# A change to a kernel

A Trainium2 kernel in Tile. Each change is traced through the code before it is run; then its result is given, and at the end why.

## The inputs

From the reference program:

~~~python
D_MODEL = 1024
BATCH = 1
SEQ = 2048
DEPTH = 1
MIX_WIDTH = D_MODEL
SB_WIDTH = D_MODEL // 2
SB_HEADS = 8
SB_HEAD_DIM = SB_WIDTH // SB_HEADS
POOL_WIDTH = MIX_WIDTH - SB_WIDTH
POOL_WINDOWS = (2, 4, 8, 16)
POOL_GROUPS = len(POOL_WINDOWS)
POOL_GROUP_DIM = POOL_WIDTH // POOL_GROUPS
IN_WIDTH = 3 * SB_WIDTH + POOL_WIDTH
D_FF = -(-8 * D_MODEL // (3 * 256)) * 256
Q_BLOCK = 128
N_MOD = 6
EPS = 1e-6
kernel_name = "hybrid_stickbreak_pool_block"
_drawn_inputs = setup_inputs
def setup_inputs(seed: int = 0) -> dict:
    key = jax.random.key(seed)
    ks = jax.random.split(key, 16)
    f32 = jnp.float32
    def nrm(k, shape, fan_in):
        return jax.random.normal(k, shape, f32) * fan_in ** -0.5
    def gain(k):
        return 1.0 + 0.05 * jax.random.normal(k, (DEPTH, D_MODEL), f32)
    return {
        "x": jax.random.normal(ks[0], (BATCH, SEQ, D_MODEL), f32),
        "c": jax.random.normal(ks[1], (BATCH, D_MODEL), f32),
        "w_cond": nrm(ks[2], (DEPTH, D_MODEL, N_MOD * D_MODEL), D_MODEL),
        "b_cond": 0.01 * jax.random.normal(ks[3], (DEPTH, N_MOD * D_MODEL), f32),
        "g_mix_pre": gain(ks[4]),
        "g_mix_post": gain(ks[5]),
        "w_in": nrm(ks[6], (DEPTH, D_MODEL, IN_WIDTH), D_MODEL),
        "w_pool": nrm(ks[7], (DEPTH, POOL_GROUPS, POOL_GROUP_DIM, POOL_GROUP_DIM), POOL_GROUP_DIM),
        "pool_scale": 1.0 + 0.1 * jax.random.normal(ks[8], (DEPTH, POOL_WIDTH), f32),
        "w_out": nrm(ks[9], (DEPTH, MIX_WIDTH, D_MODEL), MIX_WIDTH),
        "g_ffn_pre": gain(ks[10]),
        "g_ffn_post": gain(ks[11]),
        "w_gate": nrm(ks[12], (DEPTH, D_MODEL, D_FF), D_MODEL),
        "w_up": nrm(ks[13], (DEPTH, D_MODEL, D_FF), D_MODEL),
        "w_down": nrm(ks[14], (DEPTH, D_FF, D_MODEL), D_FF),
    }
def setup_inputs(seed=0):
    import zlib
    import numpy as np
    out = dict(_drawn_inputs(seed))
    spreads = {}
    factors = {'b_cond': 3.724}
    for name, (base, spread) in spreads.items():
        noise = np.random.default_rng([zlib.crc32(name.encode()), seed]).standard_normal(out[name].shape)
        drawn = base * np.exp(spread * noise) if base else spread * noise
        out[name] = __import__('jax').numpy.asarray(drawn.astype(out[name].dtype))
    for name, factor in factors.items():
        out[name] = (out[name] * factor).astype(out[name].dtype)
    return out
~~~

## The kernel

This version passes the check below.

~~~python
from contextlib import ExitStack
import concourse.bass as bass
import concourse.tile as tile
from concourse import mybir
from concourse.masks import make_identity
from concourse._compat import with_exitstack
F32 = mybir.dt.float32
F32R = mybir.dt.float32r
AF = mybir.ActivationFunctionType
ALU = mybir.AluOpType
ET = mybir.EngineType
PSUM = bass.MemoryType.PSUM
DRAM = bass.MemoryType.DRAM
P = 128
S = 2048
D = 1024
KC = D // P
HEADS = 8
DH = 64
SBW = 512
NG = 4
DFF = 2816
NF = DFF // P
TB = 512
NTB = S // TB
EPS = 1e-6
NEG = -1e30
SPILL = 12
PIECES = 8
OFF = 5
GAP = 3
class Item:
    def __init__(self, name, src, piece, lows, pre=(None, None), hooks=None, needs=None):
        self.name, self.src, self.piece, self.lows = name, src, piece, lows
        self.pre, self.hooks, self.needs = pre, hooks or {}, needs
        self.w32 = None
        self.w = [None, None]
        self.ready = [False, False]
@with_exitstack
def block_kernel(ctx, tc, x, c, w_cond, b_cond, g_mix_pre, g_mix_post, w_in, w_pool,
                 pool_scale, w_out, g_ffn_pre, g_ffn_post, w_gate, w_up, w_down, out):
    nc = tc.nc
    xf = x[0]
    of = out[0]
    w_cond, w_in, w_out = w_cond[0], w_in[0], w_out[0]
    w_gate, w_up, w_down = w_gate[0], w_up[0], w_down[0]
    w_pool = w_pool[0]
    def raw(ap):
        return ap.bitcast(F32)
    def split(hi, lo, src, low):
        nc.scalar.copy(hi, src)
        low.tensor_tensor(lo, src, raw(hi), ALU.subtract)
    def rows(w):
        return w.rearrange("(kc p) n -> p kc n", p=P)
    def mm3(ps, left, right, first, last):
        (lh, ll), (rh, rl) = left, right
        nc.tensor.matmul(ps, lh, rh, start=first, stop=False)
        nc.tensor.matmul(ps, lh, rl, start=False, stop=False)
        nc.tensor.matmul(ps, ll, rh, start=False, stop=last)
    def open_pool(stack, name, bufs=1, side=None):
        kw = {"side": side} if side else {}
        return stack.enter_context(tc.tile_pool(name=name, bufs=bufs, reuse_waits="tile", **kw))
    dram = ctx.enter_context(tc.tile_pool(name="dram", bufs=1, space=DRAM))
    def dt(name, shape):
        return dram.tile(shape, F32, tag=name, name=name)
    qd = [[dt(f"qd{i}_{tb}", [2, P, TB]) for tb in range(NTB)] for i in range(4)]
    kd = [[dt(f"kd{i}_{tb}", [2, P, TB]) for tb in range(NTB)] for i in range(4)]
    vd = [dt(f"vd{i}", [TB, HEADS, 2, DH]) for i in range(NTB)]
    mtd = [[dt(f"mtd{tb}_{k}", [P, TB]) for k in range(KC)] for tb in range(NTB)]
    x1d = [[dt(f"x1d{tb}_{t}", [P, D]) for t in range(4)] for tb in range(NTB)]
    gd = [[dt(f"gd{tb}_{f}", [P, TB]) for f in range(SPILL)] for tb in range(NTB)]
    gmd = dt("gmd", [P, D])
    gfd = dt("gfd", [P, D])
    order = ExitStack()
    order.enter_context(tc.manual_schedule(engines={ET.PE, ET.Activation, ET.DVE, ET.Pool}))
    psp = ctx.enter_context(tc.tile_pool(name="ps", bufs=1, space=PSUM, reuse_waits="tile"))
    const = ctx.enter_context(tc.tile_pool(name="const", bufs=1))
    wring = open_pool(ctx, "wring")
    rowp = open_pool(ctx, "rows")
    def psum(tag, bufs, name):
        return psp.tile([P, TB], F32, tag=tag, bufs=bufs, name=name)
    mm_ps = lambda name: psum("mm", 4, name)
    z_ps = lambda name: psum("z", 2, name)
    t_ps = lambda name: psum("wt", 1, name)
    av_ps = lambda name: psum("av", 1, name)
    ident = const.tile([P, P], F32, tag="ident", name="ident")
    make_identity(nc, ident)
    mhalf = const.tile([P, 1], F32, tag="mhalf", name="mhalf")
    nc.vector.memset(mhalf, -0.5)
    mods = {n: const.tile([P, KC], F32, tag=n, name=n) for n in ("am", "bm", "af", "bf")}
    ident_r = const.tile([P, P], F32R, tag="ident_r", name="ident_r")
    nc.vector.tensor_copy(ident_r, ident)
    ones = const.tile([P, P], F32, tag="ones", name="ones")
    nc.vector.memset(ones, 1.0)
    neg_r = const.tile([P, P], F32R, tag="neg_r", name="neg_r")
    rcnt = const.tile([P, 16], F32, tag="rcnt", name="rcnt")
    colv = const.tile([P, 68], F32, tag="colv", name="colv")
    cs = const.tile([P, KC], F32, tag="cs", name="cs")
    halo = [const.tile([P, 16], F32, tag=f"halo{g}", name=f"halo{g}") for g in range(NG)]
    pos = 0
    last_wt = -GAP
    urgent, side, slow = [], [], []
    passed = set()
    def run_side(force=False):
        nonlocal last_wt
        if not side:
            return False
        earliest, wt, op = side[0]
        if not force and (pos < earliest or (wt and pos - last_wt < GAP)):
            return False
        side.pop(0)
        if wt:
            last_wt = pos
        op()
        return True
    def do(op, wt=False, earliest=0):
        side.append((earliest, wt, op))
    def mark(name):
        do(lambda: passed.add(name))
    def require(name):
        while name not in passed:
            assert side, name
            run_side(True)
    def w_load(it):
        if it.w32 is None:
            it.w32 = wring.tile([P, KC * P], F32, tag="w32", bufs=3, name=f"{it.name}_32")
            nc.sync.dma_start(it.w32.rearrange("p (k n) -> p k n", k=it.src.shape[1]), it.src)
    def w_split(it, part):
        wh = wring.tile([P, TB], F32R, tag="wh", bufs=3, name=f"{it.name}_h{part}")
        wl = wring.tile([P, TB], F32R, tag="wl", bufs=3, name=f"{it.name}_l{part}")
        split(wh, wl, it.w32[:, part * TB:(part + 1) * TB], it.lows[part])
        it.w[part] = wh, wl
    items = []
    fp = {}
    def background():
        for n, it in enumerate(items):
            nxt = items[n + 1] if n + 1 < len(items) else None
            for a in (it, nxt):
                if a is not None and a.needs:
                    require(a.needs)
            if n + 3 < len(items):
                w_load(items[n + 3])
            for ff in range(2):
                if it.pre[ff] and not it.ready[ff]:
                    it.pre[ff]()
            for i in range(PIECES):
                for _ in range(2):
                    if urgent:
                        urgent.pop(0)()
                if nxt is not None:
                    if i in (1, 5):
                        w_split(nxt, i // 4)
                    if i in (2, 6) and nxt.pre[i // 4] and "pool" in fp:
                        nxt.pre[i // 4]()
                        nxt.ready[i // 4] = True
                it.piece(it, i)
                if i in it.hooks:
                    urgent.extend(it.hooks[i])
                yield
    bg = background()
    every = 12
    def piece():
        nonlocal pos
        if next(bg, 0) == 0:
            return False
        pos += 1
        if pos % 2 == 0 or len(side) > 6:
            run_side()
        if slow and pos % every == 0:
            slow.pop(0)()
        return True
    def rstd_of(pool, ss, name):
        v = pool.tile([P, 1], F32, tag="rs_v", bufs=2, name=f"{name}_v")
        nc.vector.tensor_scalar(v, ss, 1.0 / D, EPS, ALU.mult, ALU.add)
        r = pool.tile([P, 1], F32, tag="rs_r", bufs=2, name=f"{name}_r")
        nc.gpsimd.tensor_tensor(r, v, mhalf, ALU.pow)
        return r
    def prep(name, src, dst, a, b, earliest):
        state = {}
        def load(j):
            xt = rowp.tile([P, D], F32, tag="xt", bufs=2, name=f"{name}_xt{j}")
            nc.sync.dma_start(xt, src(j))
            state["xt", j] = xt
        def norm_a(j):
            xs = rowp.tile([P, D], F32, tag="xs", bufs=1, name=f"{name}_xs{j}")
            ss = rowp.tile([P, 1], F32, tag="ss", bufs=2, name=f"{name}_ss{j}")
            nc.scalar.activation(xs, state["xt", j], AF.Square, accum_out=ss)
            state["xs", j] = xs
            state["r", j] = rstd_of(rowp, ss, f"{name}{j}")
        def norm_b(j):
            nc.vector.tensor_scalar_mul(state["xs", j], state["xt", j], state["r", j])
        def turn(j, half):
            pt = t_ps(f"{name}_pt{j}_{half}")
            xs = state["xs", j]
            for i in range(4):
                kc = 4 * half + i
                nc.tensor.transpose(pt[:, i * P:(i + 1) * P], xs[:, kc * P:(kc + 1) * P], ident)
            state["pt"] = pt
        def modulate(j, half):
            pt = state["pt"]
            h32 = rowp.tile([P, 4, P], F32, tag="h32", bufs=2, name=f"{name}_h{j}_{half}")
            for i in range(4):
                kc = 4 * half + i
                if half:
                    nc.scalar.activation(h32[:, i, :], pt[:, i * P:(i + 1) * P], AF.Identity,
                                         bias=b[:, kc:kc + 1], scale=a[:, kc:kc + 1])
                else:
                    nc.vector.tensor_scalar(h32[:, i, :], pt[:, i * P:(i + 1) * P],
                                            a[:, kc:kc + 1], b[:, kc:kc + 1], ALU.mult, ALU.add)
            state["h32"] = h32
        def put(j, half):
            cols = slice(j * P, (j + 1) * P)
            ks = slice(4 * half, 4 * half + 4)
            split(dst[0][:, ks, cols], dst[1][:, ks, cols], state["h32"], (nc.gpsimd, nc.vector)[half])
        do(lambda: load(0), earliest=earliest)
        do(lambda: load(1))
        do(lambda: norm_a(0))
        do(lambda: norm_b(0))
        for j in range(4):
            do(lambda j=j: turn(j, 0), wt=True)
            do(lambda j=j: modulate(j, 0))
            def middle(j=j):
                put(j, 0)
                turn(j, 1)
            do(middle, wt=True)
            def later(j=j):
                modulate(j, 1)
                if j < 3:
                    norm_a(j + 1)
            do(later)
            def end(j=j):
                put(j, 1)
                if j < 3:
                    norm_b(j + 1)
                if j + 2 < 4:
                    load(j + 2)
            do(end)
        mark(name)
    pp = ExitStack()
    pj = open_pool(pp, "proj", side="right")
    pro = ExitStack()
    cond = open_pool(pro, "cond")
    neg32 = cond.tile([P, P], F32, tag="neg32", name="neg32")
    nc.gpsimd.memset(neg32, 0.0)
    nc.gpsimd.affine_select(out=neg32, in_=neg32, compare_op=ALU.is_gt, fill=NEG, base=0,
                            pattern=[[-1, P]], channel_multiplier=1)
    nc.vector.tensor_copy(neg_r, neg32)
    for j in range(16):
        nc.gpsimd.memset(rcnt[:, j:j + 1], 1.0 / (j + 1))
    for g in range(NG):
        nc.gpsimd.memset(halo[g], 0.0)
    c_sb = cond.tile([P, KC], F32, tag="c", name="c_sb")
    nc.sync.dma_start(c_sb, c[0].rearrange("(p kc) -> p kc", p=P))
    vrows = cond.tile([P, P], F32, tag="vrows", name="vrows")
    nc.sync.dma_start(vrows[0:48, :], b_cond[0].rearrange("(r q) -> r q", q=P))
    nc.sync.dma_start(vrows[48:56, :], g_mix_pre[0].rearrange("(r q) -> r q", q=P))
    nc.sync.dma_start(vrows[56:64, :], g_ffn_pre[0].rearrange("(r q) -> r q", q=P))
    nc.sync.dma_start(vrows[64:68, :], pool_scale[0].rearrange("(r q) -> r q", q=P))
    nc.scalar.activation(cs, c_sb, AF.Sigmoid)
    nc.vector.tensor_tensor(cs, cs, c_sb, ALU.mult)
    tv = t_ps("tv")
    nc.tensor.transpose(tv[:, 0:68], vrows[0:68, :], ident[0:68, 0:68])
    nc.vector.tensor_copy(colv, tv[:, 0:68])
    wc_rows = w_cond.rearrange("(p kc) n -> p kc n", p=P)
    def cond_load(pool, bufs, part, kc):
        wc = pool.tile([P, D], F32, tag="wc", bufs=bufs, name=f"wc{part}_{kc}")
        nc.sync.dma_start(wc, wc_rows[:, kc, part * D:(part + 1) * D])
        return wc
    def cond_step(acc, wc, kc):
        if kc == 0:
            nc.vector.tensor_scalar_mul(acc, wc, cs[:, 0:1])
        else:
            nc.vector.scalar_tensor_tensor(acc, wc, cs[:, kc:kc + 1], acc, ALU.mult, ALU.add)
    def column_part(acc, part, dst):
        ps = t_ps(f"cp{part}")
        for kc in range(KC):
            nc.tensor.matmul(ps[:, kc:kc + 1], acc[:, kc * P:(kc + 1) * P], ones[:, 0:1],
                             start=True, stop=True)
        nc.vector.tensor_tensor(dst, ps[:, 0:KC], colv[:, part * KC:(part + 1) * KC], ALU.add)
    def scale_part(acc, part, dst, g0):
        column_part(acc, part, dst)
        nc.vector.scalar_tensor_tensor(dst, dst, 1.0, colv[:, g0:g0 + KC], ALU.add, ALU.mult)
    def rest_of_cond():
        nonlocal last_wt
        for part, kind, dst, g0 in ((2, "gate", gmd, g_mix_post), (3, "column", mods["bf"], None),
                                    (4, "scale", mods["af"], 56), (5, "gate", gfd, g_ffn_post)):
            acc = pj.tile([P, D], F32, tag="acc", name=f"acc{part}")
            wc = cond_load(pj, 1, part, 0)
            for kc in range(KC):
                yield
                cond_step(acc, wc, kc)
                if kc + 1 < KC:
                    wc = cond_load(pj, 1, part, kc + 1)
            if kind == "gate":
                bg2 = [pj.tile([P, D], F32, tag="wc", bufs=1, name=f"gb{part}_0")]
                nc.sync.dma_start(bg2[0], b_cond[:, part * D:(part + 1) * D].to_broadcast((P, D)))
                yield
                for half in range(2):
                    cols = slice(half * TB, (half + 1) * TB)
                    ps = mm_ps(f"gp{part}_{half}")
                    nc.tensor.matmul(ps, ones, acc[:, cols], start=True, stop=True)
                    nc.vector.tensor_tensor(acc[:, cols], ps, bg2[0][:, cols], ALU.add)
                gb = pj.tile([P, D], F32, tag="wc", bufs=1, name=f"gb{part}_1")
                nc.sync.dma_start(gb, g0.to_broadcast((P, D)))
                yield
                nc.gpsimd.tensor_tensor(acc, acc, gb, ALU.mult)
                nc.sync.dma_start(dst, acc)
            else:
                yield
                (column_part if kind == "column" else scale_part)(acc, part, dst, *([g0] if g0 else []))
    base = {"q": 0, "k": SBW, "u": 3 * SBW}
    up = pj
    wp = [(pj.tile([P, P], F32R, tag=f"wph{g}", name=f"wph{g}"),
           pj.tile([P, P], F32R, tag=f"wpl{g}", name=f"wpl{g}")) for g in range(NG)]
    ht = [(pj.tile([P, KC, TB], F32R, tag="hth", bufs=2, name=f"hth{tb}"),
           pj.tile([P, KC, TB], F32R, tag="htl", bufs=2, name=f"htl{tb}")) for tb in range(2)]
    def new_ht(tb):
        while len(ht) <= tb:
            n = len(ht)
            ht.append((pj.tile([P, KC, TB], F32R, tag="hth", bufs=2, name=f"hth{n}"),
                       pj.tile([P, KC, TB], F32R, tag="htl", bufs=2, name=f"htl{n}")))
    def pair(src, name):
        eh = pj.tile([P, TB], F32R, tag="eh", bufs=2, name=f"{name}h")
        el = pj.tile([P, TB], F32R, tag="el", bufs=2, name=f"{name}l")
        split(eh, el, src, nc.vector)
        return eh, el
    def store_qk(ps, dst, name):
        for l, e in enumerate(pair(ps, name)):
            nc.sync.dma_start(dst[l], raw(e))
    def store_v(tb, j, ps):
        for l, e in enumerate(pair(ps, f"v{tb}_{j}")):
            nc.sync.dma_start(vd[tb][j * P:(j + 1) * P, :, l, :], raw(e).rearrange("p (h d) -> p h d", d=DH))
    def pool_ops(tb, ps, g):
        win = 2 << g
        st = {}
        def take():
            u = up.tile([P, 16 + TB], F32, tag="u", name=f"u{g}_{tb}")
            nc.scalar.copy(u[:, 16:], ps)
            nc.gpsimd.tensor_copy(u[:, 0:16], halo[g])
            nc.gpsimd.tensor_copy(halo[g], u[:, TB:TB + 16])
            st["u"] = st["prev"] = u
        def double(n):
            step = 1 << n
            ahead = 2 * step - 1
            cur = up.tile([P, 16 + TB], F32, tag=f"us{n % 2}", name=f"us{g}_{tb}_{n}")
            prev = st["prev"]
            nc.vector.tensor_tensor(cur[:, ahead:], prev[:, ahead:], prev[:, ahead - step:16 + TB - step], ALU.add)
            st["prev"] = cur
        def mean():
            u, prev = st["u"], st["prev"]
            m = up.tile([P, TB], F32, tag="um", name=f"um{g}_{tb}")
            nc.vector.scalar_tensor_tensor(m, prev[:, 16:], 1.0 / win, u[:, 16:], ALU.mult, ALU.subtract)
            if tb == 0:
                first = up.tile([P, 16], F32, tag="uf", name=f"uf{g}")
                nc.vector.tensor_tensor(first[:, 0:win], prev[:, 16:16 + win], rcnt[:, 0:win], ALU.mult)
                nc.vector.tensor_tensor(m[:, 0:win], first[:, 0:win], u[:, 16:16 + win], ALU.subtract)
            st["m"] = m
        def halves():
            st["m"] = pair(st["m"], f"um{g}_{tb}")
        def product():
            st["py"] = mm_ps(f"y{g}_{tb}")
            mm3(st["py"], wp[g], st["m"], True, True)
        def finish():
            y = up.tile([P, TB], F32, tag="um", name=f"uy{g}_{tb}")
            nc.vector.tensor_scalar_mul(y, st["py"], colv[:, 64 + g:65 + g])
            nc.sync.dma_start(mtd[tb][4 + g], y)
        return [take] + [lambda n=n: double(n) for n in range(g + 1)] + [mean, halves, product, finish]
    def chunk_item(name, src, lows, h, done, needs=None):
        state = {}
        def run(it, k):
            if k == 0:
                state["ps"] = mm_ps(name)
            wh, wl = it.w[k // 4]
            cols = slice((k % 4) * P, (k % 4 + 1) * P)
            hi, lo = h()
            mm3(state["ps"], (wh[:, cols], wl[:, cols]), (hi[:, k, :], lo[:, k, :]), k == 0, k == KC - 1)
        return Item(name, src, run, lows, hooks={KC - 1: [lambda: done(state["ps"])]}, needs=needs)
    def v_items(tb):
        pss = {}
        made = []
        for kp in range(4):
            def run(it, i, kp=kp):
                kk, t = i // 4, i % 4
                if kp == 0 and i < 4:
                    pss[t] = mm_ps(f"v{tb}_{t}")
                k = 2 * kp + kk
                hi, lo = ht[tb]
                cols = slice(t * P, (t + 1) * P)
                mm3(pss[t], (hi[:, k, cols], lo[:, k, cols]), it.w[kk], k == 0, k == KC - 1)
            hooks = {4 + t: [lambda t=t: store_v(tb, t, pss[t])] for t in range(4)} if kp == 3 else None
            made.append(Item(f"wv{tb}_{kp}", rows(w_in)[:, 2 * kp:2 * kp + 2, 2 * SBW:3 * SBW], run,
                             (nc.gpsimd, nc.gpsimd), hooks=hooks, needs=f"x{tb}"))
        return made
    def proj_items(tb):
        made = []
        for kind, m in [(kind, m) for m in range(4) for kind in "qk"] + [("u", g) for g in range(NG)]:
            n0 = base[kind] + m * P
            def done(ps, kind=kind, m=m):
                if kind == "u":
                    for op in pool_ops(tb, ps, m):
                        do(op)
                else:
                    store_qk(ps, (qd if kind == "q" else kd)[m][tb], f"{kind}{m}_{tb}")
            made.append(chunk_item(f"w{kind}{m}_{tb}", rows(w_in)[:, :, n0:n0 + P], (nc.gpsimd, nc.gpsimd),
                                   lambda: ht[tb], done, needs=f"x{tb}"))
        return made[:8] + v_items(tb) + made[8:]
    fst = ExitStack()
    def open_ffn():
        pool = open_pool(fst, "ffn", side="right")
        fp["pool"] = pool
        fp["h2"] = (pool.tile([P, KC, TB], F32R, tag="h2h", name="h2h0"),
                    pool.tile([P, KC, TB], F32R, tag="h2l", name="h2l0"))
    def row_items(kind, tb, nf, w, source, gates, xsrc, dst, needs=None):
        st = {}
        w_rows = w.rearrange("(f p) n -> p f n", p=P)
        def begin():
            pool = fp["pool"]
            st["ss"] = pool.tile([P, 4, 2], F32, tag="fss", bufs=2, name=f"ss{kind}{tb}")
            st["g"] = pool.tile([P, D], F32, tag="gmf", bufs=1, name=f"g{kind}{tb}")
            nc.sync.dma_start(st["g"], gates)
        def g_split(nh, f):
            pool = fp["pool"]
            src = source(f, nh)
            gh = pool.tile([P, TB], F32R, tag="gh", bufs=3, name=f"gh{kind}{tb}_{nh}_{f}")
            gl = pool.tile([P, TB], F32R, tag="gl", bufs=3, name=f"gl{kind}{tb}_{nh}_{f}")
            split(gh, gl, src, nc.vector)
            st[nh, f] = gh, gl
        def take(nh, t):
            y = fp["pool"].tile([P, TB], F32, tag="y", bufs=8, name=f"y{kind}{tb}_{nh}_{t}")
            if t % 2:
                nc.scalar.copy(y, st["ps", nh, t])
            else:
                nc.vector.tensor_copy(y, st["ps", nh, t])
            st["y", nh, t] = y
            do(lambda: squares(nh, t))
            if nh:
                do(lambda: root(t))
                do(lambda: scale(t))
                do(lambda: add(t))
        def squares(nh, t):
            junk = fp["pool"].tile([P, TB], F32, tag="s", bufs=2, name=f"j{kind}{tb}_{nh}_{t}")
            nc.scalar.activation(junk, st["y", nh, t], AF.Square, accum_out=st["ss"][:, t, nh:nh + 1])
            if nh and t < 2:
                load_x(t)
        def load_x(t):
            xt = rowp.tile([P, D], F32, tag="xt", bufs=2, name=f"xr{kind}{tb}_{t}")
            nc.sync.dma_start(xt, xsrc(t))
            st["x", t] = xt
        def root(t):
            ss = st["ss"]
            nc.vector.tensor_tensor(ss[:, t, 0:1], ss[:, t, 0:1], ss[:, t, 1:2], ALU.add)
            st["r", t] = rstd_of(rowp, ss[:, t, 0:1], f"r{kind}{tb}_{t}")
        def scale(t):
            for nh in range(2):
                y = st["y", nh, t]
                nc.vector.scalar_tensor_tensor(y, y, st["r", t], st["g"][:, nh * TB:(nh + 1) * TB], ALU.mult, ALU.mult)
        def add(t):
            for nh in range(2):
                y, cols = st["y", nh, t], slice(nh * TB, (nh + 1) * TB)
                nc.gpsimd.tensor_tensor(y, y, st["x", t][:, cols], ALU.add)
                nc.sync.dma_start(dst(t)[:, cols], y)
            if t + 2 < 4:
                load_x(t + 2)
        made = []
        for nh in range(2):
            for pr in range(nf // 2):
                def run(it, i, nh=nh, pr=pr):
                    if nh == pr == i == 0:
                        begin()
                    ff, t = i // 4, i % 4
                    f = 2 * pr + ff
                    if f == 0:
                        st["ps", nh, t] = mm_ps(f"{kind}{tb}_{nh}_{t}")
                    gh, gl = st[nh, f]
                    cols = slice(t * P, (t + 1) * P)
                    mm3(st["ps", nh, t], (gh[:, cols], gl[:, cols]), it.w[ff], f == 0, f == nf - 1)
                last = pr == nf // 2 - 1
                made.append(Item(f"w{kind}{tb}_{nh}_{pr}", w_rows[:, 2 * pr:2 * pr + 2, nh * TB:(nh + 1) * TB], run,
                                 (nc.gpsimd, nc.vector),
                                 pre=[lambda nh=nh, f=2 * pr + ff: g_split(nh, f) for ff in range(2)],
                                 hooks={4 + t: [lambda nh=nh, t=t: take(nh, t)] for t in range(4)} if last else None,
                                 needs=needs))
        return made
    def staged(name, src):
        t = fp["pool"].tile([P, TB], F32, tag="st", bufs=3, name=name)
        nc.sync.dma_start(t, src)
        return t
    class Ahead:
        def __init__(self, name, keys, src):
            self.name, self.keys, self.src, self.made = name, keys, src, {}
        def fetch(self, n):
            if n < len(self.keys) and n not in self.made:
                self.made[n] = staged(f"{self.name}_{n}", self.src(self.keys[n]))
        def get(self, key):
            n = self.keys.index(key)
            self.fetch(n)
            self.fetch(n + 1)
            return self.made[n]
    def out_items(tb):
        ahead = Ahead(f"mix{tb}", [(nh, k) for nh in range(2) for k in range(KC)], lambda key: mtd[tb][key[1]])
        made = row_items("o", tb, KC, w_out, lambda f, nh: ahead.get((nh, f)), gmd,
                         lambda t: xf[tb * TB + t * P:tb * TB + (t + 1) * P, :], lambda t: x1d[tb][t],
                         needs=f"att{tb}")
        return made
    def ffn_items(tb):
        G = {}
        held = {}
        def g_done(ps, f):
            s = fp["pool"].tile([P, TB], F32, tag="s", bufs=2, name=f"s{tb}_{f}")
            nc.scalar.activation(s, ps, AF.Sigmoid)
            held[f] = s, ps
            urgent.append(lambda: nc.vector.tensor_tensor(s, s, ps, ALU.mult))
        def u_done(ps, f):
            s, _ = held.pop(f)
            g = fp["pool"].tile([P, TB], F32, tag="st" if f < SPILL else f"G{f}",
                                bufs=3 if f < SPILL else 1, name=f"G{tb}_{f}")
            nc.vector.tensor_tensor(g, s, ps, ALU.mult)
            if f < SPILL:
                nc.sync.dma_start(gd[tb][f], g)
            else:
                G[f] = g
        up_part = []
        for f in range(NF):
            for wname, src, done in (("g", w_gate, g_done), ("u", w_up, u_done)):
                up_part.append(chunk_item(f"w{wname}{tb}_{f}", rows(src)[:, :, f * P:(f + 1) * P], (nc.gpsimd, nc.vector),
                                          lambda: fp["h2"], lambda ps, f=f, done=done: done(ps, f), needs=f"h{tb}"))
        ahead = Ahead(f"gs{tb}", [(nh, f) for nh in range(2) for f in range(SPILL)], lambda key: gd[tb][key[1]])
        down = row_items("d", tb, NF, w_down, lambda f, nh: G[f] if f >= SPILL else ahead.get((nh, f)), gfd,
                         lambda t: x1d[tb][t], lambda t: of[tb * TB + t * P:tb * TB + (t + 1) * P, :])
        return up_part, down
    def prep_x(tb, earliest):
        def go():
            new_ht(tb)
            prep(f"x{tb}", lambda j: xf[tb * TB + j * P:tb * TB + (j + 1) * P, :], ht[tb], mods["am"], mods["bm"], earliest)
        go()
    def prep_h(tb, earliest):
        if tb:
            pool = fp["pool"]
            fp["h2"] = (pool.tile([P, KC, TB], F32R, tag="h2h", name=f"h2h{tb}"),
                        pool.tile([P, KC, TB], F32R, tag="h2l", name=f"h2l{tb}"))
        prep(f"h{tb}", lambda j: x1d[tb][j], fp["h2"], mods["af"], mods["bf"], earliest)
    at = {}
    def put_items(name, made):
        at[name] = len(items)
        items.extend(made)
    for tb in range(NTB):
        put_items(f"p{tb}", proj_items(tb))
    ups, downs = zip(*(ffn_items(tb) for tb in range(NTB)))
    put_items("o0", out_items(0))
    put_items("o1", out_items(1))
    put_items("u0", ups[0])
    put_items("d0", downs[0])
    put_items("u1", ups[1])
    put_items("o2", out_items(2))
    put_items("d1", downs[1])
    put_items("u2", ups[2])
    put_items("o3", out_items(3))
    put_items("d2", downs[2])
    put_items("u3", ups[3])
    put_items("d3", downs[3])
    events = {}
    def on(name, plus, op):
        events.setdefault(at[name] * PIECES + plus, []).append(op)
    on("p1", 1, lambda: prep_x(2, 0))
    on("p2", 1, lambda: prep_x(3, 0))
    def to_ffn():
        while urgent or side:
            if urgent:
                urgent.pop(0)()
            else:
                run_side(True)
        pp.close()
        open_ffn()
    on("o0", 0, to_ffn)
    on("o1", 6, lambda: prep_h(0, 0))
    on("d0", 1, lambda: prep_h(1, 0))
    on("d1", 1, lambda: prep_h(2, 0))
    on("d2", 1, lambda: prep_h(3, 0))
    def step():
        for op in events.pop(pos, ()):
            op()
        return piece()
    for it in items[:1]:
        w_load(it)
    accs = [cond.tile([P, D], F32, tag="pacc", bufs=2, name=f"acc{part}") for part in range(2)]
    wcs = {(1, kc): cond_load(cond, 10, 1, kc) for kc in range(KC)}
    prep_x(0, 0)
    for kc in range(KC):
        wcs[0, kc] = cond_load(cond, 10, 0, kc)
        cond_step(accs[1], wcs[1, kc], kc)
        if kc == 1:
            w_split(items[0], 0)
        if kc == 3:
            w_split(items[0], 1)
    for _ in range(4):
        run_side(True)
    for it in items[1:3]:
        w_load(it)
    scale_part(accs[1], 1, mods["am"], 48)
    for kc in range(KC):
        cond_step(accs[0], wcs[0, kc], kc)
    column_part(accs[0], 0, mods["bm"])
    for g in range(NG):
        w32 = cond.tile([P, P], F32, tag="wp32", bufs=2, name=f"wp32_{g}")
        nc.sync.dma_start(w32, w_pool[g])
        split(wp[g][0], wp[g][1], w32, nc.gpsimd)
    while side:
        run_side(True)
    pro.close()
    prep_x(1, 3 * PIECES)
    rest = rest_of_cond()
    next(rest)
    N_REST = 40
    def rest_step():
        if next(rest, 1) is None:
            slow.append(rest_step)
    slow.append(rest_step)
    attst = ExitStack()
    att = open_pool(attst, "att", bufs=2)
    units = [(h, tb, sc) for tb in range(NTB) for h in range(HEADS) for sc in range(tb, -1, -1)]
    steps = [(u, i) for u in units for i in range(4)]
    kv, qts, prevs, avs, wss = {}, {}, {}, {}, {}
    scans, waiting = [], []
    def unit_loads(n):
        if n >= len(units):
            return
        h, tb, sc = units[n]
        hp, j = h // 2, h % 2
        r = slice(j * DH, (j + 1) * DH)
        if sc == tb:
            qt = att.tile([P, 2, TB], F32R, tag="qt", bufs=2, name=f"qt{h}_{tb}")
            for l in range(2):
                nc.sync.dma_start(raw(qt[l * DH:(l + 1) * DH]), qd[hp][tb][:, r, :].rearrange("l d t -> d l t"))
            qts[h, tb] = qt
        kt = att.tile([P, TB], F32R, tag="kt", bufs=2, name=f"kt{h}_{tb}_{sc}")
        for l in range(2):
            nc.sync.dma_start(raw(kt[l * DH:(l + 1) * DH]), kd[hp][sc][l, r, :])
        vt = att.tile([P, 4, P], F32R, tag="vt", bufs=4, name=f"vt{h}_{tb}_{sc}")
        nc.sync.dma_start(raw(vt), vd[sc].rearrange("(b p) h l d -> h p b (l d)", p=P)[h])
        kv[units[n]] = kt, vt
    def weights_step(u, i):
        h, tb, sc = u
        diag = sc == tb
        kt, qt = kv[u][0], qts[h, tb]
        L = (i + 1) * P if diag else TB
        nm = f"{h}_{tb}_{sc}_{i}"
        z = z_ps(f"z{nm}")
        keys = kt[:, 0:L]
        nc.tensor.matmul(z[:, 0:L], qt[:, 0, i * P:(i + 1) * P], keys, start=True, stop=False)
        nc.tensor.matmul(z[:, 0:L], qt[:, 1, i * P:(i + 1) * P], keys, start=False, stop=not diag)
        if diag:
            nc.tensor.matmul(z[:, i * P:L], ident_r, neg_r, start=False, stop=True)
        sg = att.tile([P, TB], F32, tag="sg", bufs=3, name=f"sg{nm}")
        nc.scalar.activation(sg[:, 0:L], z[:, 0:L], AF.Sigmoid, scale=0.125)
        nc.scalar.activation(z[:, 0:L], z[:, 0:L], AF.Sigmoid, scale=-0.125)
        scans.append((u, i, z, sg, L, nm))
    def scan_step(u, i, z, sg, L, nm):
        diag = u[1] == u[2]
        pr = att.tile([P, TB + 1], F32, tag="pr", bufs=6, name=f"pr{nm}")
        if diag:
            nc.vector.memset(pr[:, L:L + 1], 1.0)
        else:
            nc.vector.tensor_copy(pr[:, L:L + 1], prevs[i][:, 0:1])
        nc.vector.tensor_tensor_scan(pr[:, 0:L][:, ::-1], z[:, 0:L][:, ::-1], sg[:, 0:L],
                                     pr[:, L:L + 1], ALU.mult, ALU.bypass)
        w = att.tile([P, TB], F32, tag="w", bufs=OFF + 4, name=f"w{nm}")
        nc.gpsimd.tensor_tensor(w[:, 0:L], sg[:, 0:L], pr[:, 1:L + 1], ALU.mult)
        prevs[i] = pr
        wss.setdefault(u, []).append(w)
    def turn_step(u, b):
        h, tb, sc = u
        i0 = b if sc == tb else 0
        lo0 = i0 * P
        nm = f"{h}_{tb}_{sc}_{b}"
        wt = t_ps(f"wt{nm}")
        for i in range(i0, 4):
            nc.tensor.transpose(wt[:, i * P:(i + 1) * P], wss[u][i][:, b * P:(b + 1) * P], ident)
        wh = att.tile([P, TB], F32R, tag="wth", bufs=3, name=f"wth{nm}")
        wl = att.tile([P, TB], F32R, tag="wtl", bufs=3, name=f"wtl{nm}")
        split(wh[:, lo0:], wl[:, lo0:], wt[:, lo0:], nc.vector)
        return wh, wl, lo0
    def values_step(u, b, wh, wl, lo0):
        h, tb, sc = u
        hp, j = h // 2, h % 2
        first = sc == tb and b == 0
        last = sc == 0 and b == 3
        if first:
            avs[h, tb] = av_ps(f"av{h}_{tb}")
        av = avs[h, tb]
        vb = kv[u][1][:, b, :]
        nc.tensor.matmul(av[:, lo0:], vb, wh[:, lo0:], start=first, stop=False)
        nc.tensor.matmul(av[:, lo0:], vb, wl[:, lo0:], start=False, stop=last)
        if last:
            def leave():
                o1 = att.tile([DH, TB], F32, tag="o1", bufs=1, name=f"o1_{h}_{tb}")
                nc.scalar.copy(o1, av[DH:P, :])
                nc.vector.tensor_tensor(o1, av[0:DH, :], o1, ALU.add)
                nc.sync.dma_start(mtd[tb][hp][j * DH:(j + 1) * DH, :], o1)
                if h == HEADS - 1:
                    passed.add(f"att{tb}")
            urgent.append(leave)
    def attention():
        nonlocal last_wt
        for n in range(len(steps) + OFF + 2):
            if n < len(steps):
                u, i = steps[n]
                if i == 0:
                    if n == 0:
                        unit_loads(0)
                    unit_loads(n // 4 + 1)
                weights_step(u, i)
            area = (2.5 if n < len(steps) and steps[n][0][1] == steps[n][0][2] else 4.0) / 4 if n < len(steps) else 0.0
            yield area / 3
            if len(scans) > 1 or n >= len(steps) and scans:
                scan_step(*scans.pop(0))
            if OFF <= n < len(steps) + OFF:
                while pos - last_wt < GAP and step():
                    pass
                last_wt = pos
                u, b = steps[n - OFF]
                waiting.append((u, b, *turn_step(u, b)))
            yield area / 3
            if len(waiting) > 1 or n >= len(steps) + OFF and waiting:
                values_step(*waiting.pop(0))
            yield area / 3
    W = [8 * (2.5 + 4.0 * tb) for tb in range(NTB)]
    marks = [(0.0, (at["p0"] + 14) * PIECES), (W[0], (at["p1"] + 17) * PIECES),
             (W[0] + W[1], (at["o1"] - 7) * PIECES), (sum(W), (at["o3"] - 8) * PIECES)]
    def goal(w):
        for (w0, p0), (w1, p1) in zip(marks, marks[1:]):
            if w <= w1:
                return p0 + (p1 - p0) * (w - w0) / (w1 - w0)
        return marks[-1][1]
    spent = 0.0
    while pos < marks[0][1]:
        step()
    for share in attention():
        spent += share
        while pos < goal(spent):
            step()
    while "att3" not in passed:
        step()
    attst.close()
    while step():
        pass
    while urgent or side:
        if urgent:
            urgent.pop(0)()
        else:
            run_side(True)
    order.close()
    fst.close()
_INS = ["x", "c", "w_cond", "b_cond", "g_mix_pre", "g_mix_post", "w_in", "w_pool", "pool_scale",
        "w_out", "g_ffn_pre", "g_ffn_post", "w_gate", "w_up", "w_down"]
_OUT = ((1, S, D), "float32")
def kernel(**inputs):
    import numpy as _np
    import concourse.bacc as _bacc
    from concourse.bass_utils import run_bass_kernel_spmd as _run
    nc = _bacc.Bacc("TRN2", target_bir_lowering=False, num_devices=1)
    arrays, args = {}, []
    for name in _INS:
        a = _np.ascontiguousarray(inputs[name])
        arrays[f"in_{name}_dram"] = a
        args.append(nc.dram_tensor(f"in_{name}_dram", a.shape, mybir.dt.from_np(a.dtype), kind="ExternalInput").ap())
    o = nc.dram_tensor("out_0_dram", _OUT[0], F32, kind="ExternalOutput").ap()
    with tile.TileContext(nc) as tc:
        block_kernel(tc, *args, o)
    r = _run(nc, [arrays], core_ids=[0])
    return r.results[0]["out_0_dram"]
~~~

## The check

Each version is built for the chip and then run in the instruction-level simulator with its race detector on. The run must end, and the outputs must be finite and agree with the reference within bounds. A version can fail by a data race, a semaphore race, a deadlock, NaN or inf, wrong values, a read of memory that it has not written, or a refusal by the build. The simulator fills memory that was never written with NaN and refuses most reads of bytes that still belong to an earlier tile. Tile gives a tile its slot at its first write; tiles of one tag take their slots in the order in which the code first writes them, while other ready work may be reordered; a deadlock over slots is found when the kernel is built.

## Change 1, to the kernel above

~~~diff
--- before.py
+++ after.py
@@ -98,23 +98,24 @@
     cs = const.tile([P, KC], F32, tag="cs", name="cs")
     halo = [const.tile([P, 16], F32, tag=f"halo{g}", name=f"halo{g}") for g in range(NG)]
     pos = 0
-    last_wt = -GAP
+    last_wt = last_side = -GAP
     urgent, side, slow = [], [], []
     passed = set()
     def run_side(force=False):
-        nonlocal last_wt
+        nonlocal last_wt, last_side
         if not side:
             return False
-        earliest, wt, op = side[0]
-        if not force and (pos < earliest or (wt and pos - last_wt < GAP)):
+        gap, wt, op = side[0]
+        if not force and (pos - last_side < gap or (wt and pos - last_wt < GAP)):
             return False
         side.pop(0)
         if wt:
             last_wt = pos
+        last_side = pos
         op()
         return True
-    def do(op, wt=False, earliest=0):
-        side.append((earliest, wt, op))
+    def do(op, wt=False, gap=1):
+        side.append((gap, wt, op))
     def mark(name):
         do(lambda: passed.add(name))
     def require(name):
@@ -164,8 +165,7 @@
         if next(bg, 0) == 0:
             return False
         pos += 1
-        if pos % 2 == 0 or len(side) > 6:
-            run_side()
+        run_side()
         if slow and pos % every == 0:
             slow.pop(0)()
         return True
@@ -175,7 +175,7 @@
         r = pool.tile([P, 1], F32, tag="rs_r", bufs=2, name=f"{name}_r")
         nc.gpsimd.tensor_tensor(r, v, mhalf, ALU.pow)
         return r
-    def prep(name, src, dst, a, b, earliest):
+    def prep(name, src, dst, a, b):
         state = {}
         def load(j):
             xt = rowp.tile([P, D], F32, tag="xt", bufs=2, name=f"{name}_xt{j}")
@@ -212,17 +212,17 @@
             cols = slice(j * P, (j + 1) * P)
             ks = slice(4 * half, 4 * half + 4)
             split(dst[0][:, ks, cols], dst[1][:, ks, cols], state["h32"], (nc.gpsimd, nc.vector)[half])
-        do(lambda: load(0), earliest=earliest)
+        do(lambda: load(0))
         do(lambda: load(1))
-        do(lambda: norm_a(0))
-        do(lambda: norm_b(0))
+        do(lambda: norm_a(0), gap=6)
+        do(lambda: norm_b(0), gap=3)
         for j in range(4):
-            do(lambda j=j: turn(j, 0), wt=True)
+            do(lambda j=j: turn(j, 0), wt=True, gap=3)
             do(lambda j=j: modulate(j, 0))
             def middle(j=j):
                 put(j, 0)
                 turn(j, 1)
-            do(middle, wt=True)
+            do(middle, wt=True, gap=3)
             def later(j=j):
                 modulate(j, 1)
                 if j < 3:
@@ -234,7 +234,7 @@
                     norm_b(j + 1)
                 if j + 2 < 4:
                     load(j + 2)
-            do(end)
+            do(end, gap=3)
         mark(name)
     pp = ExitStack()
     pj = open_pool(pp, "proj", side="right")
@@ -297,7 +297,7 @@
                 yield
                 for half in range(2):
                     cols = slice(half * TB, (half + 1) * TB)
-                    ps = mm_ps(f"gp{part}_{half}")
+                    ps = t_ps(f"gp{part}_{half}")
                     nc.tensor.matmul(ps, ones, acc[:, cols], start=True, stop=True)
                     nc.vector.tensor_tensor(acc[:, cols], ps, bg2[0][:, cols], ALU.add)
                 gb = pj.tile([P, D], F32, tag="wc", bufs=1, name=f"gb{part}_1")
@@ -358,13 +358,14 @@
         def halves():
             st["m"] = pair(st["m"], f"um{g}_{tb}")
         def product():
-            st["py"] = mm_ps(f"y{g}_{tb}")
+            st["py"] = t_ps(f"y{g}_{tb}")
             mm3(st["py"], wp[g], st["m"], True, True)
         def finish():
             y = up.tile([P, TB], F32, tag="um", name=f"uy{g}_{tb}")
             nc.vector.tensor_scalar_mul(y, st["py"], colv[:, 64 + g:65 + g])
             nc.sync.dma_start(mtd[tb][4 + g], y)
-        return [take] + [lambda n=n: double(n) for n in range(g + 1)] + [mean, halves, product, finish]
+        return [(take, False)] + [(lambda n=n: double(n), False) for n in range(g + 1)] + [
+            (mean, False), (halves, False), (product, True), (finish, False)]
     def chunk_item(name, src, lows, h, done, needs=None):
         state = {}
         def run(it, k):
@@ -397,13 +398,13 @@
             n0 = base[kind] + m * P
             def done(ps, kind=kind, m=m):
                 if kind == "u":
-                    for op in pool_ops(tb, ps, m):
-                        do(op)
+                    for op, wt in pool_ops(tb, ps, m):
+                        do(op, wt)
                 else:
                     store_qk(ps, (qd if kind == "q" else kd)[m][tb], f"{kind}{m}_{tb}")
             made.append(chunk_item(f"w{kind}{m}_{tb}", rows(w_in)[:, :, n0:n0 + P], (nc.gpsimd, nc.gpsimd),
                                    lambda: ht[tb], done, needs=f"x{tb}"))
-        return made[:8] + v_items(tb) + made[8:]
+        return v_items(tb) + made if tb < 2 else made[8:] + v_items(tb) + made[:8]
     fst = ExitStack()
     def open_ffn():
         pool = open_pool(fst, "ffn", side="right")
@@ -528,17 +529,15 @@
         down = row_items("d", tb, NF, w_down, lambda f, nh: G[f] if f >= SPILL else ahead.get((nh, f)), gfd,
                          lambda t: x1d[tb][t], lambda t: of[tb * TB + t * P:tb * TB + (t + 1) * P, :])
         return up_part, down
-    def prep_x(tb, earliest):
-        def go():
-            new_ht(tb)
-            prep(f"x{tb}", lambda j: xf[tb * TB + j * P:tb * TB + (j + 1) * P, :], ht[tb], mods["am"], mods["bm"], earliest)
-        go()
-    def prep_h(tb, earliest):
+    def prep_x(tb):
+        new_ht(tb)
+        prep(f"x{tb}", lambda j: xf[tb * TB + j * P:tb * TB + (j + 1) * P, :], ht[tb], mods["am"], mods["bm"])
+    def prep_h(tb):
         if tb:
             pool = fp["pool"]
             fp["h2"] = (pool.tile([P, KC, TB], F32R, tag="h2h", name=f"h2h{tb}"),
                         pool.tile([P, KC, TB], F32R, tag="h2l", name=f"h2l{tb}"))
-        prep(f"h{tb}", lambda j: x1d[tb][j], fp["h2"], mods["af"], mods["bf"], earliest)
+        prep(f"h{tb}", lambda j: x1d[tb][j], fp["h2"], mods["af"], mods["bf"])
     at = {}
     def put_items(name, made):
         at[name] = len(items)
@@ -561,8 +560,8 @@
     events = {}
     def on(name, plus, op):
         events.setdefault(at[name] * PIECES + plus, []).append(op)
-    on("p1", 1, lambda: prep_x(2, 0))
-    on("p2", 1, lambda: prep_x(3, 0))
+    on("p1", 1, lambda: prep_x(2))
+    on("p2", 1, lambda: prep_x(3))
     def to_ffn():
         while urgent or side:
             if urgent:
@@ -572,42 +571,76 @@
         pp.close()
         open_ffn()
     on("o0", 0, to_ffn)
-    on("o1", 6, lambda: prep_h(0, 0))
-    on("d0", 1, lambda: prep_h(1, 0))
-    on("d1", 1, lambda: prep_h(2, 0))
-    on("d2", 1, lambda: prep_h(3, 0))
+    on("o1", 6, lambda: prep_h(0))
+    on("d0", 1, lambda: prep_h(1))
+    on("d1", 1, lambda: prep_h(2))
+    on("d2", 1, lambda: prep_h(3))
     def step():
         for op in events.pop(pos, ()):
             op()
         return piece()
-    for it in items[:1]:
-        w_load(it)
+    first = []
+    for j in range(4):
+        xt = cond.tile([P, D], F32, tag="pxt", bufs=2, name=f"pxt{j}")
+        nc.sync.dma_start(xt, xf[j * P:(j + 1) * P, :])
+        xs = cond.tile([P, D], F32, tag="pxs", bufs=4, name=f"pxs{j}")
+        ss = cond.tile([P, 1], F32, tag="pss", bufs=2, name=f"pss{j}")
+        nc.scalar.activation(xs, xt, AF.Square, accum_out=ss)
+        nc.vector.tensor_scalar_mul(xs, xt, rstd_of(cond, ss, f"px{j}"))
+        first.append(xs)
     accs = [cond.tile([P, D], F32, tag="pacc", bufs=2, name=f"acc{part}") for part in range(2)]
-    wcs = {(1, kc): cond_load(cond, 10, 1, kc) for kc in range(KC)}
-    prep_x(0, 0)
-    for kc in range(KC):
-        wcs[0, kc] = cond_load(cond, 10, 0, kc)
-        cond_step(accs[1], wcs[1, kc], kc)
-        if kc == 1:
+    parts = [(part, kc) for part in (1, 0) for kc in range(KC)]
+    wcs = {}
+    def next_wc(n):
+        if n < len(parts):
+            wcs[parts[n]] = cond_load(cond, 8, *parts[n])
+    for n in range(8):
+        next_wc(n)
+    w_load(items[0])
+    pts = {}
+    def first_turn(j, half):
+        pt = pts[j, half] = (mm_ps if not half or j == 3 else z_ps if j < 2 else av_ps)(f"fpt{j}_{half}")
+        for i in range(4):
+            kc = 4 * half + i
+            nc.tensor.transpose(pt[:, i * P:(i + 1) * P], first[j][:, kc * P:(kc + 1) * P], ident)
+    def first_put(j, half):
+        pt = pts[j, half]
+        h32 = rowp.tile([P, 4, P], F32, tag="h32", bufs=2, name=f"fh{j}_{half}")
+        for i in range(4):
+            kc = 4 * half + i
+            a, b = mods["am"][:, kc:kc + 1], mods["bm"][:, kc:kc + 1]
+            if j % 2:
+                nc.scalar.activation(h32[:, i, :], pt[:, i * P:(i + 1) * P], AF.Identity, bias=b, scale=a)
+            else:
+                nc.vector.tensor_scalar(h32[:, i, :], pt[:, i * P:(i + 1) * P], a, b, ALU.mult, ALU.add)
+        cols, ks = slice(j * P, (j + 1) * P), slice(4 * half, 4 * half + 4)
+        split(ht[0][0][:, ks, cols], ht[0][1][:, ks, cols], h32, nc.vector if j % 2 else nc.gpsimd)
+    for j in range(4):
+        first_turn(j, 0)
+    for j in range(3):
+        first_turn(j, 1)
+    for n, (part, kc) in enumerate(parts):
+        cond_step(accs[part], wcs[part, kc], kc)
+        next_wc(n + 8)
+        if n == 7:
+            scale_part(accs[1], 1, mods["am"], 48)
             w_split(items[0], 0)
-        if kc == 3:
             w_split(items[0], 1)
-    for _ in range(4):
-        run_side(True)
-    for it in items[1:3]:
-        w_load(it)
-    scale_part(accs[1], 1, mods["am"], 48)
-    for kc in range(KC):
-        cond_step(accs[0], wcs[0, kc], kc)
+            for it in items[1:3]:
+                w_load(it)
     column_part(accs[0], 0, mods["bm"])
+    for j in range(4):
+        first_put(j, 0)
+    first_turn(3, 1)
+    for j in range(4):
+        first_put(j, 1)
+    passed.add("x0")
     for g in range(NG):
         w32 = cond.tile([P, P], F32, tag="wp32", bufs=2, name=f"wp32_{g}")
         nc.sync.dma_start(w32, w_pool[g])
         split(wp[g][0], wp[g][1], w32, nc.gpsimd)
-    while side:
-        run_side(True)
     pro.close()
-    prep_x(1, 3 * PIECES)
+    prep_x(1)
     rest = rest_of_cond()
     next(rest)
     N_REST = 40
~~~

### Trace

1. The diff, in order.
- `run_side`: `earliest` is replaced by a spacing `gap` against the new `last_side`. Host-side order only.
- `piece`: `run_side()` is called once at every position, and the `len(side) > 6` clause goes.
- `prep`: gaps of 6 and 3 on the norm, turn, middle and end ops. Touches tags `xt`, `xs`, `h32`, `wt`.
- `rest_of_cond`: gate products move from `mm_ps` (4 bufs) to `t_ps` (tag `wt`, 1 buf).
- `pool_ops`: product moves to `t_ps` and is flagged wt.
- `proj_items`: the order becomes v, q/k, u for tb 0 and 1, and u, v, q/k for tb 2 and 3. Touches tag `mm` and the `qd`/`kd`/`vd` timing.
- `prep_x`/`prep_h`: the argument is dropped.
- Prologue: x block 0 is normalised in `cond` tiles and transposed into `mm`, `z` and `av` banks, and weight loads are streamed in 8 `wc` bufs.

2. Prologue banks. `first_turn(j, 0)` takes four `mm` tiles, `first_turn(0..2, 1)` takes two `z` and one `av`, and `scale_part`/`column_part` take `wt`. That is 4+2+1+1 = 8 banks. `first_turn(3, 1)` takes a fifth `mm`; it follows `first_put(0..3, 0)`, which already issued the reads of all four. The `wc` ring has 8 bufs and `next_wc(n + 8)` comes after `cond_step` n has read its tile. `pxt` with 2 bufs is read by the Square and the multiply before load j+2. `mods["am"]` and `mods["bm"]` are written by `scale_part` and `column_part` before any `first_put`. No circular wait appears here.

3. Operands of the prologue. PSUM is read only by `nc.scalar.activation` and `nc.vector.tensor_scalar`. The GpSimd `split` reads `h32` and `ht`, both SBUF, so the Trainium skill's rule that GpSimd cannot touch PSUM holds. `items[0]` is now a `wv0_0` item with a [128, 2, 512] source; `k=it.src.shape[1]` gives 2×512 = 1024 columns, which fills `w32`.

4. Do the gate products in `wt` collide with a pending transpose? `slow` runs at positions 12k. Counting yields, the `wt` uses fall at k = 9, 19, 28, 37: positions 108, 228, 336, 444. `prep_x(1)` runs load 1, load 2, norm_a 8, norm_b 11, then turn 14, modulate 15, middle 18, later 19, end 22, repeating every 11 positions, with the mark at 56. The u0 ops of p0 enter at 105: take 105, double 106, mean 107, halves 108, product 109, finish 110. At 108 no `wt` tile is pending, so that first one closes. The later three depend on the interleaving with attention.

5. Does `wt` with one buffer trap product against `turn_step`? product sets `last_wt = pos`; attention executes `while pos - last_wt < GAP and step()`, and finish has gap 1 at the head of the FIFO, so it is issued at the next position, before the next turn. Closed by that loop.

6. Are q, k and v stored before attention reads them? Attention starts at position 14×8 = 112; p0 now has 4 v and 8 q/k items, ending at 96. For tb 1 the first load is near 112 + 17.5×7.6 = 245, while wq0 and wk0 of p1 end at (16+6)×8 = 176. For tb 2 it comes near 500, and p2 ends at 384. These reads are covered.

7. The `mm` ring under the new order. A u item takes one `mm` tile, and its reader is `take`: `nc.scalar.copy(u[:, 16:], ps)`. `take` is not urgent; `done` puts it on `side` with `do(op, wt)`. A v group takes four `mm` tiles in its first four pieces: `if kp == 0 and i < 4: pss[t] = mm_ps(...)`. With 4 bufs, all four u tiles need their `take` issued around the start of the v group whenever v directly follows u.

8. That happens in p2 and p3, from `made[8:] + v_items(tb) + made[:8]`, and at the p0→p1 border. Take p2: `at["p2"]` = 32, position 256. Its u items are 32..35, positions 256..287; its v group starts with item 36, position 288. u0's `done` is popped in the piece starting at 264, so its `take` enters `side` then.

9. What stands before it in `side`? `on("p2", 1, lambda: prep_x(3))` fires at 257 and appends all of prep x3. `run_side` examines only `side[0]`, so u0's `take` waits behind the whole prep. Earliest schedule: load 258, load 259, norm_a 265, norm_b 268, turn 271, modulate 272, middle 275, later 276, end 279; then ends at 290, 301, 312 and the mark at 313. u0's `take` comes no sooner than 314. Attention's updates to `last_wt` and leftover p1 pool ops (its u3 enters at 257 as well) can only push it later.

10. Could something drain `side` sooner? `require` forces ops only for a missing name. Items 32..47 need `x2`, already forced when item 31 looks at item 32. `x3` is first needed at item 47, position 376. `to_ffn` is at 512. The attention loop calls `step`, which is unforced. Nothing drains it between 257 and 288.

11. At position 288 the four `mm` slots therefore hold u0..u3 of p2 with no reader issued. `pss[0] = mm_ps("v2_0")` and its first matmul need a slot, and the release of u0 depends on `take`, 26 or more positions later in program order. PE, Activation, DVE and Pool run in written order under `manual_schedule`. Behind the blocked matmul on PE are the remaining x3 transposes (turn 1, second half at about 297), attention's z matmuls and its transposes. On Activation, ahead of `take`, are `modulate(j, 1)` reading those transposes and sigmoids reading those z tiles. So PE waits for Activation's `take`, and Activation waits for PE work behind the stuck matmul. The cycle is closed.

12. The p0→p1 border. u3's `take` enters in the piece at 128 and v_3 of p1 is written at 131; only three `run_side` calls lie between. It is tight; p2 does not depend on it.

13. Forecast. The `mm` cycle in p2 is independent of engine timing, since the gaps place u0's `take` at 314 at the earliest against the allocation at 288. It precedes any question of values, and should appear as a slot deadlock when the kernel is built. The `wt` sharing at 228, 336 and 444 is a lesser possible fault of the same kind.

Verdict before the run: it deadlocks (chance of passing: 4 in 100).

### Result

The version deadlocked.

~~~text
DeadlockException: Deadlock detected!
Tile qt2_1_3761 (needed by I-3762, InstDMACopy from kernel.py::666) is waiting for a slot of tag 'qt' of pool 'att' (bufs=2); all of that tag's slots are held by qt0_1_2876, qt1_1_3278.
Tile kt1_1_0_3511 (needed by I-3512, InstDMACopy from kernel.py::670) is waiting for a slot of tag 'kt' of pool 'att' (bufs=2); all of that tag's slots are held by kt0_1_0_3107, kt1_1_1_3281.
Tile wq0_2_32_3497 (needed by I-3498, InstDMACopy from kernel.py::128) is waiting for a slot of tag 'w32' of pool 'wring' (bufs=3); all of that tag's slots are held by wv2_1_32_3213, wv2_2_32_3320, wv2_3_32_3418.
Tile v2_0_3424 (needed by I-3425, InstMatmult from kernel.py::57) is waiting for a slot of tag 'mm' of pool 'ps' (bufs=4); all of that tag's slots are held by wu0_2_3010, wu1_2_3121, wu2_2_3215, wu3_2_3322.
Tile vt2_1_1_3767 (needed by I-3768, InstDMACopy from kernel.py::672) is waiting for a slot of tag 'vt' of pool 'att' (bufs=4); all of that tag's slots are held by vt0_1_0_3110, vt0_1_1_2882, vt1_1_0_3514, vt1_1_1_3284.
Tile wc4_6_3549 (needed by I-3550, InstDMACopy from kernel.py::267) is waiting for a slot of tag 'wc' of pool 'proj' (bufs=1); all of that tag's slots are held by wc4_5_3394.
Tile xro0_0_6868 (needed by I-6869, InstDMACopy from kernel.py::448) is waiting for a slot of tag 'xt' of pool 'rows' (bufs=2); all of that tag's slots are held by x3_xt2_3431, x3_xt3_3602.
If the tiles on a line above must be live at the same time, raise bufs= for their tag or give some of them another tag.
  line 800, in kernel: with tile.TileContext(nc) as tc:
~~~

## Trying a fix

Steps 8 to 11 found this. Tile v2_0_3424 waits for tag mm, whose four slots wu0_2 to wu3_2 hold; x3_xt3_3602 shows prep x3 ahead. Prep must follow those takes, and v must not follow u; step 4's wt pairing at 336 needs its reader issued too.

~~~diff
--- before.py
+++ after.py
@@ -168,4 +168,6 @@
         run_side()
         if slow and pos % every == 0:
+            if pos == last_wt:
+                run_side(True)
             slow.pop(0)()
         return True
@@ -405,5 +407,5 @@
             made.append(chunk_item(f"w{kind}{m}_{tb}", rows(w_in)[:, :, n0:n0 + P], (nc.gpsimd, nc.gpsimd),
                                    lambda: ht[tb], done, needs=f"x{tb}"))
-        return v_items(tb) + made if tb < 2 else made[8:] + v_items(tb) + made[:8]
+        return v_items(tb) + made if tb < 2 else made[8:] + made[:8] + v_items(tb)
     fst = ExitStack()
     def open_ffn():
@@ -562,5 +564,5 @@
         events.setdefault(at[name] * PIECES + plus, []).append(op)
     on("p1", 1, lambda: prep_x(2))
-    on("p2", 1, lambda: prep_x(3))
+    on("p2", 4 * PIECES + 1, lambda: prep_x(3))
     def to_ffn():
         while urgent or side:
~~~

Prep x3 now enters at 289, behind every pool op of p2, and the q/k tiles claim the u slots one per eight positions from 288, where v claimed four at once. The forced reader empties wt before a slow product, 336 included. Risks: prep x3 may be partly forced at 376, the tight p0 to p1 border stays, and the deadlock may have hidden a later fault. The counts leave slack, so passing is likelier than not. Chance of passing: 72 in 100.

The patched version passed the check.

The pass confirms that the `mm` order was the fault and that the patch cures it; the patched version was not run on a chip. "v must not follow u" is too strong: at the p0 to p1 border v still follows u, and that version passed. No run tested a hunk alone, so the forced `wt` reader is not proven necessary. Given up: v ahead of q/k in blocks 2 and 3, and x3's start at 257.

## Why change 1 failed

PE runs in written order under `manual_schedule`, so the reader that frees a PSUM slot must be written before the matmul that takes that slot, unless neither the reader nor anything ahead of it waits on PE work behind that matmul. In the original kernel v stood before u. The u items of blocks 0 to 2 were followed by q/k items that take one `mm` tile each, those of block 3 by `to_ffn`, which drains `side`, and `len(side) > 6` drained faster.

On a chip. The build stops while the instructions are being ordered, so no program exists and nothing reaches a chip.

The trace in hindsight. Steps 7 to 11 decided it. Step 5 holds: after a product the loop `while pos - last_wt < GAP and step()` runs on to GAP positions past its `last_wt`, and `finish`, at the head of `side` with gap 1, is issued at the first of them. Step 3 is false where it says that PSUM is read only by `nc.scalar.activation` and `nc.vector.tensor_scalar`: in the prologue `column_part` also reads it with `nc.vector.tensor_tensor`, and `tv` is read by `nc.vector.tensor_copy`. Neither runs on GpSimd, so the finding of step 3 stands. Step 12's border at p0 to p1 did not stop either build. Step 13's doubt about `wt` is not settled: the message lists no `wt` tile, and the patched version keeps the sharing but issues a pending reader before the slow operation.

To carry over. When a change reorders work items or slows a first-in-first-out queue of deferred operations, find the deferred reader of each PSUM tile and check that it is written before the first write that needs that tile's slot, or that neither it nor anything ahead of it waits on work behind that write. Count everything queued ahead of it.
